# A change to a kernel

A Trainium2 kernel in Tile. Each change is traced through the code before it is run; then its result is given, and at the end why.

## The inputs

From the reference program:

~~~python
D_MODEL = 1024
BATCH = 1
SEQ = 2048
DEPTH = 1
HEAD_DIM = D_MODEL // 16
ATTN_HEADS = 6
ATTN_WIDTH = ATTN_HEADS * HEAD_DIM
ATTN_PATTERNS = ((128, 1), (512, 4), (2048, 16))
HEADS_PER_PATTERN = ATTN_HEADS // len(ATTN_PATTERNS)
CONV_GROUPS = 4
CONV_WIDTH = CONV_GROUPS * HEAD_DIM
CONV_TAPS = 31
LRU_HEADS = 6
LRU_WIDTH = LRU_HEADS * HEAD_DIM
LRU_CONV_TAPS = 4
LRU_C = 8.0
MIX_WIDTH = ATTN_WIDTH + CONV_WIDTH + LRU_WIDTH
D_FF = 4 * D_MODEL
RMS_EPS = 1e-6
LN_EPS = 1e-5
Q0 = 0
K0 = Q0 + ATTN_WIDTH
V0 = K0 + ATTN_WIDTH
CA0 = V0 + ATTN_WIDTH
CG0 = CA0 + CONV_WIDTH
LG0 = CG0 + CONV_WIDTH
LX0 = LG0 + LRU_WIDTH
IN_COLS = LX0 + LRU_WIDTH
kernel_name = "hymba_style_conv_dilattn_rglru_block"
_drawn_inputs = setup_inputs
def setup_inputs(seed: int = 0) -> dict:
    key = jax.random.key(seed)
    ks = jax.random.split(key, 20)
    n = jax.random.normal
    f32 = jnp.float32
    x = n(ks[0], (BATCH, SEQ, D_MODEL), f32)
    norm1_g = 1.0 + 0.02 * n(ks[1], (DEPTH, D_MODEL), f32)
    w_in = n(ks[2], (DEPTH, D_MODEL, IN_COLS), f32) * D_MODEL ** -0.5
    conv_dw_w = n(ks[3], (DEPTH, CONV_TAPS, CONV_WIDTH), f32) * CONV_TAPS ** -0.5
    conv_dw_b = 0.02 * n(ks[4], (DEPTH, CONV_WIDTH), f32)
    conv_ln_g = 1.0 + 0.02 * n(ks[5], (DEPTH, CONV_WIDTH), f32)
    conv_ln_b = 0.02 * n(ks[6], (DEPTH, CONV_WIDTH), f32)
    lru_conv_w = n(ks[7], (DEPTH, LRU_CONV_TAPS, LRU_WIDTH), f32) * LRU_CONV_TAPS ** -0.5
    lru_conv_b = 0.02 * n(ks[8], (DEPTH, LRU_WIDTH), f32)
    blk = LRU_WIDTH // LRU_HEADS
    lru_wa = n(ks[9], (DEPTH, LRU_HEADS, blk, blk), f32) * blk ** -0.5
    lru_ba = 0.02 * n(ks[10], (DEPTH, LRU_WIDTH), f32)
    lru_wx = n(ks[11], (DEPTH, LRU_HEADS, blk, blk), f32) * blk ** -0.5
    lru_bx = 0.02 * n(ks[12], (DEPTH, LRU_WIDTH), f32)
    a_c = jax.random.uniform(ks[13], (DEPTH, LRU_WIDTH), f32, 0.9, 0.999)
    a0 = a_c ** (1.0 / LRU_C)
    lru_lambda = jnp.log(a0) - jnp.log1p(-a0)
    w_out = n(ks[14], (DEPTH, MIX_WIDTH, D_MODEL), f32) * MIX_WIDTH ** -0.5
    norm2_g = 1.0 + 0.02 * n(ks[15], (DEPTH, D_MODEL), f32)
    w_up = n(ks[16], (DEPTH, D_MODEL, D_FF), f32) * D_MODEL ** -0.5
    w_down = n(ks[17], (DEPTH, D_FF, D_MODEL), f32) * D_FF ** -0.5
    final_g = 1.0 + 0.02 * n(ks[18], (D_MODEL,), f32)
    return {"x": x, "norm1_g": norm1_g, "w_in": w_in, "conv_dw_w": conv_dw_w, "conv_dw_b": conv_dw_b,
            "conv_ln_g": conv_ln_g, "conv_ln_b": conv_ln_b, "lru_conv_w": lru_conv_w, "lru_conv_b": lru_conv_b,
            "lru_wa": lru_wa, "lru_ba": lru_ba, "lru_wx": lru_wx, "lru_bx": lru_bx, "lru_lambda": lru_lambda,
            "w_out": w_out, "norm2_g": norm2_g, "w_up": w_up, "w_down": w_down, "final_g": final_g}
def setup_inputs(seed=0):
    import zlib
    import numpy as np
    out = dict(_drawn_inputs(seed))
    spreads = {}
    factors = {'norm1_g': 5.126,
     'conv_dw_b': 31.836,
     'conv_ln_g': 59.464,
     'conv_ln_b': 64.0,
     'lru_ba': 21.866,
     'lru_bx': 43.41,
     'norm2_g': 10.456,
     'final_g': 25.334,
     'lru_conv_b': 5.156}
    for name, (base, spread) in spreads.items():
        noise = np.random.default_rng([zlib.crc32(name.encode()), seed]).standard_normal(out[name].shape)
        drawn = base * np.exp(spread * noise) if base else spread * noise
        out[name] = __import__('jax').numpy.asarray(drawn.astype(out[name].dtype))
    for name, factor in factors.items():
        out[name] = (out[name] * factor).astype(out[name].dtype)
    return out
~~~

## The kernel

This version passes the check below. Parts that the changes do not touch are left out, as marked.

~~~python
import numpy as np
import concourse.bass as bass
import concourse.tile as tile
from concourse import mybir
F32 = mybir.dt.float32
F32R = mybir.dt.float32r
AF = mybir.ActivationFunctionType
OP = mybir.AluOpType
PSUM = bass.MemoryType.PSUM
P = 128
D = 1024
S = 2048
HS = 1024
NB = 512
KT = D // P
F = 4096
HD = 64
# ... lines 18 to 20 left out
NSET = FT // 2
# ... lines 22 to 29 left out
Q_T, K_T, V_T, CA_T, CG_T, LG_T, LX_T = 0, 3, 6, 9, 11, 13, 16
MIX_ORDER = [3, 4, 5, 6, 7, 0, 1, 2]
COLUMN_ORDER = ([11, 9, 12, 10, 0, 3, -1, 1, 4, 2, 5, 16, 13, 17, 14, 18, 15],
                [11, 9, 12, 10, 0, 3, 1, 4, 2, 5, 16, 13, 17, -1, 14, 18, 15])
VW = 3 * P
A11, A12, A22, S1, S2, S3, S4, A21 = range(8)
IN_SHARE, OUT_SHARE, UP_SHARE, DOWN_SHARE = 1.15, 0.7, 1.0, 1.0
# ... lines 37 to 70 left out
def body(tc, xt, w_in, w_v, w_out, w_up, w_down, vecs, lru_wa, lru_wx, consts, g_row, out, out_rows):
# ... lines 72 to 94 left out
    def X(i):
        return rounded[i // 4][:, i % 4 * HS:(i % 4 + 1) * HS]
    def ring(tiles):
        at = [0]
# ... lines 99 to 102 left out
    slot = ring([X(i) for i in range(24)])
    wide_ring = ring([X(24 + i // 2)[:, i % 2 * NB:(i % 2 + 1) * NB] for i in range(8)])
    tmp_tile = ring([fp.tile([P, NB], F32, name=f"tmp{i}") for i in range(3)])
    raw_tile = ring([fp.tile([P, NB], F32, name=f"raw{i}") for i in range(5)])
    row_tile = ring([fp.tile([P, HS], F32, name=f"row{i}") for i in range(2)])
    def z_tile():
        return zp.tile([P, HS], F32, name="z", tag="Z")
    def wide_tile():
        return wp.tile([P, HS + 32], F32, name="wide", tag="W")
    def work(h):
        return wide_tile() if h == 0 else mtile()
    def mtile():
        return mp.tile([P, 544], F32, name="m", tag="M")
# ... lines 116 to 121 left out
    def main_bank():
        taken[0] += 1
        return pm.tile([P, NB], F32, name="mm", tag="mm")
    def mix_bank():
        return px.tile([P, NB], F32, name="mb", tag="mb")
    def conv_bank():
        return pc.tile([P, NB], F32, name="cb", tag="cb")
    def low():
        return tc.high_priority(offset=LOW)
    def first():
        return tc.high_priority()
    zscr = tc.dram_tile([6, P, S], F32, name="zscr")
    vscr = tc.dram_tile([S, VW], F32, name="vscr")
# ... lines 135 to 139 left out
    rscr = tc.dram_tile([S], F32, name="rscr")
# ... lines 141 to 148 left out
    out_w = tc.dram_tile([KT, P, HS], F32, name="out_w")
    cscr = tc.dram_tile([P, HS], F32, name="cscr")
    down_w = tc.dram_tile([2 * KT, P, NB], F32, name="down_w")
    ident = cst.tile([P, P], F32, name="ident")
# ... lines 153 to 162 left out
    rcol = [cst.tile([P, HS // P], F32, name=f"rcol{h}") for h in range(2)]
# ... lines 164 to 168 left out
    def v(name, i=0, n=1):
        at = VEC[name][0] + i
        return vec[:, at:at + n]
    def setup():
        for m, w in enumerate((lru_wa, lru_wx)):
            raw = wide_tile()[:, :3 * P]
            nc.gpsimd.memset(raw, 0.0)
            for t in range(3):
                for j in range(2):
                    nc.sync.dma_start(raw[j * HD:(j + 1) * HD, t * P + j * HD:t * P + (j + 1) * HD], w[2 * t + j])
            gh, gl = X(22)[:, m * 3 * P:(m + 1) * 3 * P], X(23)[:, m * 3 * P:(m + 1) * 3 * P]
            split(raw, gh, gl)
            for part, a in ((m, gh), (2 + m, gl)):
                nc.sync.dma_start(gates_w.rearrange("t p n -> p t n")[:, :, part * P:(part + 1) * P],
                                  a.bitcast(F32).rearrange("p (t n) -> p t n", t=3))
        zero = cst.tile([P, 32], F32, name="zero")
        nc.gpsimd.memset(zero, 0.0)
        for t in range(2):
            nc.sync.dma_start(uscr[t][:, 0:32], zero)
        for t in range(3):
            nc.sync.dma_start(lscr[t][:, 0:32], zero)
        lam = v("lru_lambda", 0, 3)
        w = [splus[:, 3 * i:3 * i + 3] for i in range(5)]
        nc.scalar.activation(w[0], lam, AF.Abs)
        nc.scalar.activation(w[0], w[0], AF.Exp, scale=-1.0)
        nc.vector.tensor_scalar(w[1], w[0], 2.0, None, op0=OP.add)
        nc.vector.reciprocal(w[1], w[1])
        nc.vector.tensor_tensor(w[0], w[0], w[1], OP.mult)
        nc.vector.tensor_tensor(w[1], w[0], w[0], OP.mult)
        nc.vector.memset(w[2], 1.0 / 19)
        for n in range(17, 0, -2):
            nc.vector.tensor_tensor(w[2], w[2], w[1], OP.mult)
            nc.vector.tensor_scalar(w[2], w[2], 1.0 / n, None, op0=OP.add)
        nc.vector.scalar_tensor_tensor(w[2], w[2], 2.0, w[0], op0=OP.mult, op1=OP.mult)
        nc.vector.tensor_scalar(w[3], lam, -1.0, 0.0, op0=OP.mult, op1=OP.max)
        nc.vector.tensor_add(w[2], w[2], w[3])
        nc.vector.tensor_scalar(w[3], w[2], 8.0, None, op0=OP.mult)
        nc.vector.tensor_scalar(w[4], w[2], -8.0, None, op0=OP.mult)
    def split(raw, h, l, scale=None):
        if scale is None:
            nc.scalar.copy(h, raw)
            nc.vector.tensor_sub(l, raw, h.bitcast(F32))
        else:
            nc.scalar.activation(h, raw, AF.Copy, scale=scale)
            nc.vector.scalar_tensor_tensor(l, raw, scale, h.bitcast(F32), op0=OP.mult, op1=OP.subtract)
    def load_w(src):
        n = src.shape[-1]
        raw = raw_tile()[:, :n]
        nc.sync.dma_start(raw, src)
        h, l = wide_ring()[:, :n], wide_ring()[:, :n]
        split(raw, h, l)
        return h, l
    def products(banks, w, n, a, first_, last_):
        wh, wl = w
        ah, al = a
        sl = slice(n * P, (n + 1) * P)
        for b, bank in enumerate(banks):
            cols = slice(b * NB, (b + 1) * NB)
            nc.tensor.matmul(bank, wh[:, sl], ah[:, cols], start=first_, stop=False)
        for b, bank in enumerate(banks):
            cols = slice(b * NB, (b + 1) * NB)
            nc.tensor.matmul(bank, wh[:, sl], al[:, cols], start=False, stop=False)
        for b, bank in enumerate(banks):
            cols = slice(b * NB, (b + 1) * NB)
            nc.tensor.matmul(bank, wl[:, sl], ah[:, cols], start=False, stop=last_)
    def sum_squares(sq, k, blk, src):
        cols = slice(blk * NB, (blk + 1) * NB)
        if k == 0:
            nc.scalar.activation(sq[:, cols], src, AF.Square)
        else:
            t = tmp_tile()
            nc.scalar.activation(t, src, AF.Square)
            nc.vector.tensor_add(sq[:, cols], sq[:, cols], t)
    def total(bank, ones, pair):
        h, l = pair
        with first():
            nc.tensor.matmul(bank, ones, h, start=True, stop=False)
            nc.tensor.matmul(bank, ones, l, start=False, stop=True)
    def quarter_mean(bank, pair):
        nc.tensor.matmul(bank, ones_cr, pair[0], start=True, stop=False)
        nc.tensor.matmul(bank, ones_cr, pair[1], start=False, stop=True)
    def groups(tiles, first_pair, last_pair):
        out_, i = [], 0
        n = len(tiles)
        if first_pair:
            out_.append(tiles[:3])
            i = 3
        stop = n - 2 if last_pair else n
        while i < stop:
            out_.append(tiles[i:i + 1])
            i += 1
# ... lines 260 to 328 stand in the diff
                zc = z[:, cols]
                if t < CA_T:
                    g = t % 3
                    src = bank
                    if g == 1:
                        zc = zc.rearrange("p (r s) -> p s r", r=4)
                        src = bank.rearrange("p (s r) -> p s r", r=4)
                        r = r.rearrange("p (s r) -> p s r", r=4)
                    elif g == 2:
# ... lines 338 to 356 stand in the diff
                gates[t - CG_T] = z
            elif t < LX_T:
                nc.scalar.activation(z, z, AF.Gelu_apprx_tanh)
# ... lines 360 to 408 stand in the diff
        return nc.gpsimd
    def until(h, *tiles):
        while not all((h, t) in ready for t in tiles):
            yield 0
    def landing(h):
        for _ in range(2 if h else 4):
            yield 0
    def conv_taps(t0, n, early, tiles=(0, 1)):
        tile_, q = wide_tile if early else mtile, nc.sync if early else nc.gpsimd
        us, ys = [], []
        for t in tiles:
            us.append(tile_())
            q.dma_start(us[-1][:, :n + 30], uscr[t][:, t0 + 2:t0 + n + 32])
            ys.append(tile_()[:, :n])
        yield from landing(0 if early else 1)
        for k in range(TAPS):
            for t, u, a in zip(tiles, us, ys):
                w = v("conv_dw_w", t * TAPS + k)
                if k == 0:
                    nc.vector.tensor_scalar(a, u[:, 0:n], w, v("conv_dw_b", t), op0=OP.mult, op1=OP.add)
                else:
                    nc.vector.scalar_tensor_tensor(a, u[:, k:k + n], w, a, op0=OP.mult, op1=OP.add)
# ... lines 431 to 435 left out
    def conv_norm(t0, yc, early):
        tile_, q = wide_tile if early else mtile, nc.gpsimd
        s = tile_()[:, :NB]
        nc.vector.tensor_add(s, yc[0], yc[1])
        pair = work_pair(0 if early else 1)
        split(s, *pair)
        yield 1.4
        yield 0
        bank = conv_bank()
        total(bank, ones_cr, pair)
# ... lines 446 to 449 left out
        nc.scalar.activation(s, yc[0], AF.Square)
        nc.scalar.activation(q0, yc[1], AF.Square)
        yield 1.4
        nc.vector.tensor_add(q0, q0, s)
        pair = work_pair(0 if early else 1)
        split(q0, *pair)
        yield 1.4
        yield 0
        bank = conv_bank()
        total(bank, ones_cr, pair)
        yield 0
        nc.scalar.activation(s, bank, AF.Sqrt, bias=eps_l)
# ... lines 462 to 486 left out
    def lru_mixer(h):
        n = HS if h == 0 else NB
        for t0 in range(h * HS, (h + 1) * HS, n):
            for t in range(3):
# ... lines 491 to 503 left out
                for c in range(0, n, NB):
# ... lines 505 to 508 left out
                    for m, (dst, name) in enumerate(((r, "lru_ba"), (i, "lru_bx"))):
                        bank = mix_bank() if h and m else conv_bank()
                        wh, wl = (gw[:, part * P:(part + 1) * P] for part in (m, 2 + m))
# ... lines 512 to 539 left out
    def fetch_keys(h, g, bt, half):
        load = attn_loads(h).dma_start
        c0 = h * HS + bt * NB + half * 256
        back = (P, NB, HS)[g]
        own = slice(c0, c0 + 256)
        lead = 0 if c0 < back else P if g == 0 else 256
        width = lead + 256
        raw = mtile()[:, :NB]
        for a in range(2):
            ap = slice(a * HD, (a + 1) * HD)
            load(raw[ap, :].rearrange("p (j n) -> p j n", j=2), zscr[Q_T + g][:, own].rearrange("(j p) n -> p j n", j=2))
        lows = []
        for j in range(2 if lead else 1):
            kl = mtile_r()[:, :width if lead else NB]
            lows.append(kl)
            rows = slice(j * HD, (j + 1) * HD)
            for a in range(2):
                dst = kl[a * HD:(a + 1) * HD, :].bitcast(F32)
                if g == 0 and lead:
                    load(dst, zscr[K_T + g][rows, c0 - lead:c0 + 256])
                elif lead:
                    at = c0 // back * back
                    src = zscr[K_T + g][rows, at - back:at + back].rearrange("p (b n) -> p b n", b=2)
                    load(dst.rearrange("p (b n) -> p b n", b=2), src[:, :, c0 - at:c0 - at + 256])
                else:
                    load(dst.rearrange("p (j n) -> p j n", j=2), zscr[K_T + g][:, own].rearrange("(j p) n -> p j n", j=2))
        vv = mtile()[:, :width]
        vc = slice(g * P, (g + 1) * P)
        if g == 0:
            load(vv.rearrange("p (b c) -> p b c", c=P), vscr[c0 - lead:c0 + 256, vc].rearrange("(b p) c -> p b c", p=P))
        else:
            for at, t in ((lead, 0),) + (((0, back),) if lead else ()):
                dst = vv[:, at:at + 256].rearrange("p (u c) -> p u c", u=2)
                if g == 1:
                    base = h * HS + bt * NB - t
                    src = vscr[base:base + NB, vc].rearrange("(s r) c -> s r c", r=4)
                    load(dst, src[:, 2 * half:2 * half + 2, :])
                else:
                    base = h * HS - t
                    src = vscr[base:base + HS, vc].rearrange("(s r e) c -> s r e c", r=8, e=2)
                    at_r = bt * 4 + half * 2
                    for e in range(2):
                        load(dst[e * HD:(e + 1) * HD], src[:, at_r:at_r + 2, e, :])
        return raw, lows, vv, lead
    def split_keys(raw, lows, vv, lead):
        qs = mtile_r()
        nc.scalar.copy(qs, raw)
        nc.vector.tensor_sub(qs[HD:, :], raw[HD:, :], qs[HD:, :].bitcast(F32))
        keys = []
        for kl in lows:
            kh = mtile_r()[:, :kl.shape[-1]]
            nc.scalar.copy(kh, kl.bitcast(F32))
            nc.vector.tensor_sub(kl, kl.bitcast(F32), kh.bitcast(F32))
            keys += [(kh, kl)] if lead else [(kh[:, j * 256:(j + 1) * 256], kl[:, j * 256:(j + 1) * 256]) for j in range(2)]
        return qs, keys, vv, lead
# ... lines 595 to 601 stand in the diff
        sets = [(g, bt, half) for g in range(3) for bt in range(2) for half in range(2)]
        t0 = h * HS
        def bias_of(g):
            b = mtile()[:, :NB]
            attn_loads(h).dma_start(b, consts[:, g * NB:(g + 1) * NB])
            return b
        bias = bias_of(0)
        got = fetch_keys(h, *sets[0])
        yield from landing(h)
        qs, keys, vv, lead = split_keys(*got)
        yield 1.8
        ob, outs, turn, done = None, None, None, []
        turned = []
        def batch_end(g, bt, ob):
            nonlocal outs
            if g < 2:
                o = mtile()[:, :NB]
                if g == 0:
                    copies = [lambda: nc.scalar.copy(o, ob)]
                else:
                    copies = [lambda: nc.scalar.copy(o.rearrange("p (s r) -> p r s", r=4), ob.rearrange("p (r s) -> p r s", r=4))]
                saves = [lambda: stores(h).dma_start(oscr[g][:, t0 + bt * NB:t0 + (bt + 1) * NB], o)]
            else:
                if bt == 0:
                    outs = [mtile()[:, :NB] for _ in range(2)]
                oo = ob.rearrange("p (r s) -> p r s", r=8)
                copies = [lambda b=b, o=outs[b]: nc.scalar.copy(
# ... lines 629 to 631 left out
            if bt == 1:
                saves.append(lambda: store_stats(h, g))
            done.extend((copies, saves))
        def run_done():
            if done:
                for f in done.pop(0):
                    f()
        def values():
            nonlocal ob
            if turned[0][2] == 0:
                ob = mix_bank()
            for g, bt, u, prev, before, own, p, vv in reversed(turned):
                sl = slice(u * P, (u + 1) * P)
                for at in ((0, before), (P, own)):
                    if at[0] or prev:
                        for j in range(2):
                            hp = slice(j * HD, (j + 1) * HD)
                            c = slice(at[1] + j * HD, at[1] + (j + 1) * HD)
                            q = slice(j * 256 + at[0], j * 256 + at[0] + P)
# ... lines 651 to 656 left out
        for n, (g, bt, half) in enumerate(sets):
            for uu in range(2):
# ... lines 659 to 664 left out
                unit = g * 8 + bt * 4 + u
# ... lines 666 to 671 left out
                for j in range(2):
# ... lines 673 to 680 left out
                    src = sc if prev else sc[:, have:have + P]
# ... lines 682 to 699 left out
                def turn(g=g, bt=bt, u=u, prev=prev, before=before, own=own, sb=sb, vv=vv):
# ... lines 701 to 711 left out
                if uu and n + 1 < len(sets):
                    qs, keys, vv, lead = split_keys(*got)
# ... lines 714 to 734 left out
    def combine(h):
# ... lines 736 to 769 left out
        held = []
# ... lines 771 to 774 left out
        for b, g in parts:
            c = slice(t0 + b * NB, t0 + (b + 1) * NB)
            w = mtile()[:, :NB]
            for j in range(2):
                loads(h).dma_start(w[j * HD:(j + 1) * HD, :], wscr[g][j:j + 1, c].to_broadcast([HD, NB]))
            o = mtile()[:, :NB]
            loads(h).dma_start(o, oscr[g][:, c])
            held.append((c, g, w, o))
            yield 0
            yield 0
            if len(held) == 3:
# ... lines 786 to 788 left out
        while held:
# ... lines 790 to 792 left out
    def mixers(h):
        if h:
            yield from attention(h)
            yield from combine(h)
            yield from conv_rest(HS)
            yield from lru_mixer(h)
        else:
            yield from until(0, -1, Q_T, K_T)
            yield from attention(0)
            yield from until(0, "conv", *range(LG_T, LX_T + 3))
            yield from lru_mixer(0)
            yield from combine(0)
    def convolutions():
        yield from conv_whole(0, HS, True)
        ready.add((0, "conv"))
        yield from until(1, CA_T, CG_T)
        yield from conv_ahead(HS)
    aside, filler, chores, credit = [None], [None], [], [0.0]
    def chore():
        if chores and next(chores[0], chores) is chores:
            chores.pop(0)
    mains, seen = {}, [0]
    held_engines = (mybir.EngineType.PE, mybir.EngineType.DVE, mybir.EngineType.Activation)
    def step(gen):
        if gen[0] is None:
            return 0
        traced = nc.cur_bb.bb.instructions
        for i in traced[seen[0]:]:
            mains[i.engine] = i
# ... lines 822 to 828 stand in the diff
        if cost is None:
            gen[0] = None
        return cost or 0
    def tick(share):
        chore()
        credit[0] = min(credit[0] + share, 2.0 * share)
        if credit[0] <= 0:
            return
        cost = step(aside)
        credit[0] -= cost or step(filler)
    def hi(i):
        return X(i)[:, :NB]
    def lo(i):
        return X(i)[:, NB:]
    def f32(a):
        return a.bitcast(F32)
    def halves(raw, h, l):
        nc.scalar.copy(h, raw)
        nc.vector.tensor_sub(l, raw, f32(h))
# ... lines 848 to 858 left out
    def act_split(m, n):
        i = ACTS[m] + n
        halves(f32(lo(i)), hi(i), lo(i))
    def out_pair(w, pairs):
        if w in (2, 3):
            return X(20 + 2 * w), X(21 + 2 * w)
        i = w % 4 * 2
        return pairs[i:i + 2]
    def out_load(w, pairs):
        nc.sync.dma_start(f32(out_pair(w, pairs)[1]), out_w[CHANNELS[w]])
    def out_split(w, pairs):
        wh, wl = out_pair(w, pairs)
        halves(f32(wl), wh, wl)
    def out_matmuls(n, pairs, banks, ks):
        m, w = out_at(n)
        wh, wl = out_pair(w, pairs)
        bank = banks[n % 4]
        b0 = ACTS[m]
        for k in ks:
            sl = slice(k * P, (k + 1) * P)
            nc.tensor.matmul(bank, wh[:, sl], hi(b0 + k), start=k == 0, stop=False)
            nc.tensor.matmul(bank, wh[:, sl], lo(b0 + k), start=False, stop=False)
            nc.tensor.matmul(bank, wl[:, sl], hi(b0 + k), start=False, stop=k == KT - 1)
    def out_first(pairs):
        out_load(0, pairs)
# ... lines 884 to 894 stand in the diff
            out_load(3, pairs)
        for n0, n1 in ((0, 2), (2, 4), (4, 5), (5, 8)):
            act_load(h, 0, n0, n1)
    def low_tiles(h):
        lp = pool(f"low{h}", 1, side="right", reuse_waits="tile")
        wraw = lp.tile([P, 4 * NB], F32, name="wraw")
        more = [lp.tile([P, HS], F32R, name=f"pair{5 + i}") for i in range(3)]
        plain = lp.tile([P, 3 * NB], F32, name="low")
        rest = [lp.tile([P, NB], F32, name=f"low{i}") for i in range(13)]
        at = [wraw[:, i * NB:(i + 1) * NB] for i in range(4)] + [plain[:, i * NB:(i + 1) * NB] for i in range(3)] + rest
        return wraw, plain, at, more
    class Weights:
        def __init__(self, wraw, plain, at, pairs):
            self.wraw, self.plain, self.at, self.pairs = wraw, plain, at, pairs
        def load(self, f):
            at = self.at
            nc.sync.dma_start(at[2], w_up[f][:, 2 * NB:3 * NB])
            nc.sync.dma_start(at[0], w_up[f][:, 0:NB])
            nc.sync.dma_start(at[4 + f % 2 * 2], w_up[f][:, NB:2 * NB])
# ... lines 914 to 918 left out
        def first(self):
            halves(self.wraw[:, :HS], self.pairs[0], self.pairs[1])
# ... lines 921 to 930 left out
        def of(self, i, f):
            if i == 4:
                return self.pairs[6][:, :NB], self.pairs[6][:, NB:]
            n, c = {1: (0, 0), 6: (0, 1), 7: (2, 0), 5: (2, 1)}.get(i, (4, (i + f + 1) % 2))
            return [self.pairs[n + j][:, c * NB:(c + 1) * NB] for j in range(2)]
    def sp_order():
        queued, mark = [], [len(nc.cur_bb.bb.instructions)]
        def in_order():
            for i in nc.cur_bb.bb.instructions[mark[0]:]:
                if i.engine == mybir.EngineType.SP:
                    if queued:
                        tc.add_manual_dep(i, queued[-1].name, mybir.DependencyInfo(
# ... lines 943 to 946 left out
    def outproj(h, wts, banks, begun):
        at, pairs = wts.at, wts.pairs
        e_at = [mtile()[:, :NB] for _ in range(4)] if h else at[16:19]
        es = len(e_at)
        sq, sqt = (at[12], at[14]), at[19]
# ... lines 952 to 957 left out
        def residual(n):
            m, d, tok = where(n)
            nc.sync.dma_start(e_at[n % es], xt[d][:, tok])
        def evac(n):
            m, d, tok = where(n)
            k, e = d % 4, e_at[n % es]
            t = tiles[k]
            g = t[{(1, 0): A21, (1, 1): A22, (0, 0): A11, (0, 1): A12}[m, d // 4]]
            nc.scalar.activation(g, e, AF.Copy, scale=v("norm2_g", d))
            nc.sync.dma_start(xscr[d][:, tok], e)
            if d == 0:
                nc.scalar.activation(sq[m], e, AF.Square)
            else:
                nc.scalar.activation(sqt, e, AF.Square)
                nc.vector.tensor_add(sq[m], sq[m], sqt)
            if g is t[A22]:
                nc.sync.dma_start(ascr[k], g)
                nc.vector.tensor_add(t[S1], t[A21], g)
                if k < 2:
                    split_op(S1, k, t[S1])
            elif g is t[A11]:
                split_op(A11, k, g)
                nc.vector.tensor_sub(t[A21], g, t[A21])
                split_op(S3, k, t[A21])
                nc.vector.tensor_sub(g, t[A22], t[A21])
                split_op(S2, k, g)
            elif g is t[A12]:
                nc.vector.tensor_sub(t[A11], g, t[A11])
                if k < 2:
                    split_op(A12, k, g)
                    split_op(S4, k, t[A11])
        if not begun:
            out_second(h, pairs)
        in_order = sp_order()
# ... lines 992 to 1029 left out
    def up(h, wts, banks, rest, prologue):
        sq, tiles = rest
        at = wts.at
# ... lines 1033 to 1035 left out
        def product(i, f, bank, fresh):
            wh, wl = wts.of(i, f)
# ... lines 1038 to 1066 left out
        for f in range(NSET + 1):
            last = f == NSET - 1
# ... lines 1069 to 1117 left out
            elif not f:
                means = [(mtile_r(), mtile_r()) for m in range(2)]
# ... lines 1120 to 1166 left out
    def down_steps(h):
# ... lines 1168 to 1181 left out
        def t_load(t):
            n, kp = divmod(t, 8)
            i = PRODUCTS[n]
            def block(dst, a, b):
                rows = slice(16 * a + 2 * kp, 16 * a + 2 * kp + 2)
# ... lines 1187 to 1233 left out
    def down(h, steps, banks, hooks):
# ... lines 1235 to 1238 left out
        rp = pool(f"late{h}", 1, side="right", reuse_waits="tile")
        z0, z1 = (rp.tile([P, 4 * NB], F32, name=f"z{i}") for i in range(2))
        mrow = rp.tile([P, HS], F32, name="mrow")
        sq = {m: rp.tile([P, NB], F32, name=f"sum{m}") for m in (1, 0)}
# ... lines 1243 to 1250 left out
        def tok(m):
# ... lines 1252 to 1268 left out
        def finish(m, zs, load=None):
# ... lines 1270 to 1278 left out
            pair = mtile_r(), mtile_r()
# ... lines 1280 to 1302 left out
        def turn(bank, z, c):
# ... lines 1304 to 1369 left out
        def evac(i, j):
            if i == 1:
                nc.scalar.copy(part(u, j), banks[j])
            elif i == 7:
                nc.scalar.copy(part(vv, j), banks[j])
            elif i == 6:
                nc.vector.tensor_add(part(u, j), part(u, j), banks[j])
            else:
                z = {2: z0, 4: z1, 5: z0, 3: vv}[i]
                nc.vector.tensor_add(part(z, j), part(z, j), banks[j])
                if h and i == 5:
                    nc.vector.tensor_add(part(vv, j), part(vv, j), banks[j])
# ... lines 1382 to 1409 left out
        in_order = sp_order()
        for g in range(56):
            n, kp = divmod(g, 8)
# ... lines 1413 to 1416 left out
            if n == 6:
                hooks(kp)
            for x in range(8):
                j, kk = divmod(x, 2) if edge else (x % 4, x // 4)
# ... lines 1421 to 1425 left out
                elif kp == 7 and kk:
                    with first():
                        evac(i, j)
                if x in (3, 7) and (kp, x) not in ((7, 7), (0, 3)):
                    tick(DOWN_SHARE)
            if kp == 7:
                if i == 6:
                    nc.vector.tensor_add(vv, vv, u)
                elif i == 2:
                    chores.append(squares(0, z0, True))
                    nc.scalar.dma_start(yscr[:, :, tok(0)].rearrange("j p n -> p j n"), three(z0))
                elif i == 4:
                    chores.append(squares(1, z1, True))
                elif i == 5:
                    chores.append(finish(1, (z1, z0)))
            in_order()
        if h:
            return iter(())
        def again():
            nc.gpsimd.dma_start(three(z1), yscr[:, :, tok(0)].rearrange("j p n -> p j n"))
        return finish(0, (z1, vv), again)
# ... lines 1447 to 1477 stand in the diff
    seen[0] = len(nc.cur_bb.bb.instructions)
    main = pool("banks", 1, PSUM, reuse_waits="tile")
    banks = [main.tile([P, NB], F32, name=f"bank{i}") for i in range(4)]
    banks = banks[taken[0] % 4:] + banks[:taken[0] % 4]
    begun = 0
    for h in range(2):
        wraw, plain, at, more = low_tiles(h)
        pairs = pairs + more
        wts = Weights(wraw, plain, at, pairs)
        rest = outproj(h, wts, banks, begun)
        steps = down_steps(h)
# ... lines 1489 to 1491 left out
        def hooks(kp):
            if kp == 0:
                while aside[0] is not None:
                    tick(1e9)
            elif h == 0 and kp == 1:
                close("early0")
                nb = pool("xb1", 1, reuse_waits="tile")
                rounded[6] = nb.tile([P, 4 * HS], F32R, name="rounded7")
                state_["pairs"] = left_pairs(1)
            elif h == 0 and kp == 2:
                out_load(0, state_["pairs"])
            elif h == 0:
                for n0, n1 in ((), ((0, 2),), ((2, 4),), ((4, 5), (5, 6)), ((6, 8),), ())[kp - 2]:
                    act_load(1, 1, n0, n1)
                if kp in (3, 5, 6):
                    out_load({3: 1, 5: 2, 6: 3}[kp], state_["pairs"])
                if kp > 3:
                    act_split(1, 2 * kp - 8)
                    act_split(1, 2 * kp - 7)
                if kp == 5:
                    out_split(0, state_["pairs"])
        tail = down(h, steps, banks, hooks)
        close(f"second{h}")
        if h:
            while chores:
# ... lines 1517 to 1519 left out
        else:
            pairs = state_["pairs"]
            out_matmuls(0, pairs, banks, range(KT))
            out_second(1, pairs)
            while chores:
                chore()
            for _ in range(4):
# ... lines 1527 to 1570 left out
~~~

## The check

Each version is built for the chip and then run in the instruction-level simulator with its race detector on. The run must end, and the outputs must be finite and agree with the reference within bounds. A version can fail by a data race, a semaphore race, a deadlock, NaN or inf, wrong values, a read of memory that it has not written, or a refusal by the build. The simulator fills memory that was never written with NaN and refuses most reads of bytes that still belong to an earlier tile. Tile gives a tile its slot at its first write; tiles of one tag take their slots in the order in which the code first writes them, while other ready work may be reordered; a deadlock over slots is found when the kernel is built.

## Change 1, to the kernel above

~~~diff
--- before.py
+++ after.py
@@ -260,69 +260,114 @@
         if last_pair:
             out_.append(tiles[stop:])
         return out_
-    def project(src, group, acts, nk, evac, hook=None):
-        banks = [[main_bank() if i < 2 else mix_bank() for _ in range(2)] for i in range(len(group))]
-        w = {}
-        if not len(acts):
-            acts.between = lambda: w.update({0: load_w(src(group[0], 0))})
-        for k in range(nk):
-            while len(acts) < k + 1:
-                acts.more()
-            if hook is not None and k == hook[0]:
-                hook[1]()
-            for i, t in enumerate(group):
-                if k % 4 == 0 and (k or i not in w):
-                    w[i] = load_w(src(t, k // 4))
-                products(banks[i], w[i], k % 4, acts[k], k == 0, k == nk - 1)
-                tick(IN_SHARE)
-            while len(acts) < (min(k + 2, nk) if k < 4 else nk):
-                acts.more()
-        for i, t in enumerate(group):
-            evac(t, banks[i])
     last_x = [None]
     ready = set()
-    def inproj(h, after):
-        sq = row_tile()
-        class Acts(list):
-            between = None
-            def more(self):
-                k = len(self)
-                hh, ll = slot(), slot()
-                for blk in range(2):
+    in_order = [False]
+    def in_projections(hooks):
+        slots, units, begin = [], [], []
+        for h in range(2):
+            begin.append(len(slots))
+            for grp in groups(COLUMN_ORDER[h], h == 0, True):
+                for c0 in (0, 4) if grp[0] < 0 else (0,):
+                    now = {}
+                    for k in range(KT):
+                        for t in grp:
+                            if t < 0 or k % 4 == 0:
+                                q = slice(k // 4 * NB, (k // 4 + 1) * NB)
+                                src = w_v[k] if t < 0 else w_in[t if t < V_T else t - 3][:, q]
+                                units.append(dict(src=src, first=len(slots), lead=2 if t < 0 else 4))
+                                now[t] = units[-1]
+                            now[t]["last"] = len(slots)
+                            slots.append((h, grp, c0, k, t, now[t]))
+        turn = begin[1]
+        todo, at = [], 0
+        for n, u in enumerate(units):
+            at = max(at, u["first"] - u["lead"], units[n - 4]["last"] + 1 if n >= 4 else 0)
+            assert at <= u["first"]
+            def load(u=u):
+                raw = raw_tile()[:, :u["src"].shape[-1]]
+                nc.sync.dma_start(raw, u["src"])
+                return raw
+            def consume(raw, u=u):
+                n = raw.shape[-1]
+                u["pair"] = wide_ring()[:, :n], wide_ring()[:, :n]
+                split(raw, *u["pair"])
+            todo.append([at, len(todo), at - u["lead"] - 2, load, consume])
+        sq, r1 = row_tile(), row_tile()
+        acts = [[(slot(), slot()) for _ in range(KT)] for h in range(2)]
+        xw = [wide_tile() for _ in range(KT)]
+        def x_load(k):
+            for c in (slice(0, NB), slice(NB, HS)) if k == 0 else (slice(0, HS),):
+                last_x[0] = nc.sync.dma_start(xw[k][:, c], xt[k][:, c])
+                if k == 0 and c.start == 0:
+                    pump(0)
+        def x_whole(k):
+            hh, ll = acts[0][k]
+            x = xw[k][:, :HS]
+            for c in (slice(0, NB), slice(NB, HS)) if k == 0 else (slice(0, HS),):
+                split(x[:, c], hh[:, c], ll[:, c], v("norm1_g", k))
+                if k == 0 and c.start == 0:
+                    consume_next()
+            if k == 0:
+                nc.scalar.activation(sq, x, AF.Square)
+            else:
+                nc.scalar.activation(x, x, AF.Square)
+                nc.vector.tensor_add(sq, sq, x)
+        for k in range(KT):
+            for blk in range(2):
+                i = 2 * k + blk
+                at = turn + (4 * i - 40 if k < 4 else 2 * i - 24 if k < 6 else (0, 2, 3, 5)[i - 12])
+                def load(k=k, blk=blk):
+                    raw = raw_tile()
+                    nc.sync.dma_start(raw, xt[k][:, HS + blk * NB:HS + (blk + 1) * NB])
+                    return raw
+                def consume(raw, k=k, blk=blk):
                     cols = slice(blk * NB, (blk + 1) * NB)
-                    raw = raw_tile()
-                    dma = nc.sync.dma_start(raw, xt[k][:, h * HS + blk * NB:h * HS + (blk + 1) * NB])
-                    if h == 0:
-                        last_x[0] = dma
+                    hh, ll = acts[1][k]
                     split(raw, hh[:, cols], ll[:, cols], v("norm1_g", k))
-                    with tc.high_priority(offset=-20 if h == 0 and k == 0 else 0):
-                        sum_squares(sq, k, blk, raw)
-                    if self.between is not None:
-                        self.between()
-                        self.between = None
-                self.append((hh, ll))
-        acts = Acts()
-        if h:
-            while len(acts) < KT:
-                acts.more()
-        cols_ = groups(COLUMN_ORDER[h], h == 0, True)
-        r1 = row_tile()
-        def norm():
+                    sum_squares(sq, k, blk, raw)
+                todo.append([at, len(todo), at - 6, load, consume])
+        todo.sort(key=lambda x: x[:2])
+        loaded = []
+        def pump(s):
+            while todo and len(loaded) < 5 and todo[0][2] <= s:
+                x = todo.pop(0)
+                loaded.append((x[0], x[4], x[3]()))
+        def consume_next():
+            at, do, raw = loaded.pop(0)
+            do(raw)
+        def means(h):
+            pairs = []
             for blk in range(2):
                 cols = slice(blk * NB, (blk + 1) * NB)
-                pair = [X((8 if h else 16) + i)[:, cols] for i in range(2)]
-                split(sq[:, cols], *pair)
-                bank = main_bank() if h else (mix_bank, conv_bank)[blk]()
-                quarter_mean(bank, pair)
+                pairs.append([X((8 if h else 16) + i)[:, cols] for i in range(2)])
+                split(sq[:, cols], *pairs[-1])
+            yield
+            for blk in range(2):
+                cols = slice(blk * NB, (blk + 1) * NB)
+                bank = mix_bank()
+                quarter_mean(bank, pairs[blk])
                 nc.scalar.activation(r1[:, cols], bank, AF.Sqrt, bias=eps_r, scale=MEAN)
+            yield
+            for blk in range(2):
+                cols = slice(blk * NB, (blk + 1) * NB)
                 nc.vector.reciprocal(r1[:, cols], r1[:, cols])
+            tok = slice(h * HS, (h + 1) * HS)
+            nc.gpsimd.dma_start(rscr[tok].rearrange("(a n) -> a n", a=1), r1[0:1, :])
+            rows = mtile()[0:8, 0:P]
+            nc.gpsimd.dma_start(rows, rscr[tok].rearrange("(c p) -> c p", p=P))
+            for _ in range(6):
+                yield
+            bank = mix_bank()
+            nc.tensor.transpose(bank[:, 0:HS // P], rows, ident[0:8, 0:8])
+            nc.scalar.copy(rcol[h], bank[:, :HS // P])
+            yield
         gates = {}
-        held = []
-        tok = slice(h * HS, (h + 1) * HS)
-        ptok = slice(32 + h * HS, 32 + (h + 1) * HS)
-        def evac(t, banks):
+        def evac(h, t, banks):
+            ready.add((h, t))
             z = z_tile()
-            ready.add((h, t))
+            tok = slice(h * HS, (h + 1) * HS)
+            ptok = slice(32 + h * HS, 32 + (h + 1) * HS)
             for b, bank in enumerate(banks):
                 cols = slice(b * NB, (b + 1) * NB)
                 r = r1[:, cols]
@@ -338,19 +383,16 @@
                         zc = z.rearrange("p (r s) -> p s r", r=16)[:, b * 32:(b + 1) * 32, :]
                         src = bank.rearrange("p (s r) -> p s r", r=16)
                         r = r.rearrange("p (s r) -> p s r", r=16)
-                    with first():
-                        if t < K_T:
-                            nc.vector.scalar_tensor_tensor(zc, src, HD ** -0.5, r, op0=OP.mult, op1=OP.mult)
-                        else:
-                            nc.vector.tensor_mul(zc, src, r)
+                    if t < K_T:
+                        nc.vector.scalar_tensor_tensor(zc, src, HD ** -0.5, r, op0=OP.mult, op1=OP.mult)
+                    else:
+                        nc.vector.tensor_mul(zc, src, r)
                 else:
-                    with first():
-                        nc.vector.tensor_mul(zc, bank, r)
-                    if CA_T <= t < CG_T:
-                        nc.vector.tensor_mul(zc, zc, gates[t - CA_T][:, cols])
+                    nc.vector.tensor_mul(zc, bank, r)
             if t < CA_T:
                 nc.sync.dma_start(zscr[t][:, tok], z)
             elif t < CG_T:
+                nc.vector.tensor_mul(z, z, gates[t - CA_T])
                 nc.sync.dma_start(uscr[t - CA_T][:, ptok], z)
             elif t < LG_T:
                 nc.scalar.activation(z, z, AF.Sigmoid)
@@ -360,49 +402,57 @@
                 nc.sync.dma_start(gscr[t - LG_T][:, tok], z)
             else:
                 nc.sync.dma_start(lscr[t - LX_T][:, ptok], z)
-        def project_v():
-            if h == 0:
-                nc.sync.dma_start(ident, consts[:, 6 * 256:])
-            nc.sync.dma_start(rscr[tok].rearrange("(a n) -> a n", a=1), r1[0:1, :])
-            rows = raw_tile()[0:8, 0:P]
-            nc.sync.dma_start(rows, rscr[tok].rearrange("(c p) -> c p", p=P))
-            bank = (main_bank if h else conv_bank)()
-            nc.tensor.transpose(bank[:, 0:HS // P], rows, ident[0:8, 0:8])
-            nc.scalar.copy(rcol[h], bank[:, :HS // P])
-            for c0 in range(0, HS // P, 4):
-                banks = [main_bank()[:, :VW] for _ in range(4)]
-                for k in range(KT):
-                    wh, wl = load_w(w_v[k])
-                    ah, al = acts[k]
-                    for i, bank in enumerate(banks):
-                        c = slice((c0 + i) * P, (c0 + i + 1) * P)
-                        nc.tensor.matmul(bank, ah[:, c], wh, start=k == 0, stop=False)
-                        nc.tensor.matmul(bank, ah[:, c], wl, start=False, stop=False)
-                        nc.tensor.matmul(bank, al[:, c], wh, start=False, stop=k == KT - 1)
-                    tick(1.5 * IN_SHARE)
-                for i, bank in enumerate(banks):
-                    c = c0 + i
-                    if i % 2 == 0:
-                        z = z_tile()
-                    o = z[:, i % 2 * NB:i % 2 * NB + VW]
-                    nc.vector.tensor_scalar(o, bank, rcol[h][:, c:c + 1], None, op0=OP.mult)
-                    nc.sync.dma_start(vscr[h * HS + c * P:h * HS + (c + 1) * P, :], o)
-        for n, grp in enumerate(cols_):
-            after(n)
-            if grp[0] < 0:
-                project_v()
-                ready.add((h, -1))
-                continue
-            src = lambda t, q: w_in[t if t < V_T else t - 3][:, q * NB:(q + 1) * NB]
-            if n == 0 and h == 0:
-                project(src, grp, acts, KT, evac, (KT - 2, norm))
-            elif n == 0:
-                project(src, grp, acts, KT, lambda t, b_: held.append((t, b_)))
-                norm()
-                for t, b_ in held:
-                    evac(t, b_)
+        def evac_v(h, c0, banks):
+            for i, bank in enumerate(banks):
+                c = c0 + i
+                if i % 2 == 0:
+                    z = z_tile()
+                o = z[:, i % 2 * NB:i % 2 * NB + VW]
+                nc.vector.tensor_scalar(o, bank, rcol[h][:, c:c + 1], None, op0=OP.mult)
+                nc.sync.dma_start(vscr[h * HS + c * P:h * HS + (c + 1) * P, :], o)
+        pump(-99)
+        for k in range(KT):
+            x_load(k)
+            pump(0)
+        pump(0)
+        norms = {15 + begin[0]: means(0), 7 + turn: means(1)}
+        norm, banks, late = None, {}, []
+        for s, (h, grp, c0, k, t, unit) in enumerate(slots):
+            norm = norms.get(s, norm)
+            if norm is not None:
+                next(norm, None)
+            if s < 14 and (s == 0 or s % 2):
+                x_whole((s + 1) // 2)
+            while loaded and loaded[0][0] <= s:
+                consume_next()
+                pump(s)
+            pump(s)
+            hooks(s, begin, len(slots), h, grp, k, t)
+            if k == 0:
+                banks[t] = [main_bank() if i < 4 and (len(grp) < 3 or t != grp[2]) else mix_bank() for i in range(4 if t < 0 else 2)]
+            if t < 0:
+                wh, wl = unit["pair"]
+                ah, al = acts[h][k]
+                for i, bank in enumerate(banks[t]):
+                    c = slice((c0 + i) * P, (c0 + i + 1) * P)
+                    bank = bank[:, :VW]
+                    nc.tensor.matmul(bank, ah[:, c], wh, start=k == 0, stop=False)
+                    nc.tensor.matmul(bank, ah[:, c], wl, start=False, stop=False)
+                    nc.tensor.matmul(bank, al[:, c], wh, start=False, stop=k == KT - 1)
             else:
-                project(src, grp, acts, KT, evac)
+                products(banks[t], unit["pair"], k % 4, acts[h][k], k == 0, k == KT - 1)
+            if k == KT - 1 and t < 0:
+                evac_v(h, c0, [bank[:, :VW] for bank in banks[t]])
+                if c0:
+                    ready.add((h, -1))
+            elif k == KT - 1 and h and s < turn + KT:
+                late.append((h, t, banks[t]))
+            elif k == KT - 1 and t == grp[-1]:
+                for i in grp:
+                    evac(h, i, banks[i])
+            if late and s == turn + 10:
+                evac(*late.pop())
+            tick(IN_SHARE * (1.5 if t < 0 else 1.0))
     def loads(h):
         return nc.gpsimd
     def stores(h):
@@ -595,7 +645,7 @@
     def attention(h):
         queued = []
         def chain(i):
-            if queued:
+            if queued and not in_order[0]:
                 tc.add_manual_dep(i.ins, queued[-1].name, mybir.DependencyInfo(
                     mybir.DependencyClass.NoSync, mybir.DependencyReason.DATA), reason="chain")
             queued.append(i.ins)
@@ -822,7 +872,7 @@
         at = len(traced)
         cost = next(gen[0], None)
         for i in traced[at:]:
-            if i.engine in held_engines and i.engine in mains:
+            if i.engine in held_engines and i.engine in mains and not in_order[0]:
                 tc.add_manual_dep(i, mains[i.engine].name, mybir.DependencyInfo(
                     mybir.DependencyClass.NoSync, mybir.DependencyReason.DATA), reason="step")
         seen[0] = len(traced)
@@ -884,11 +934,10 @@
         out_load(1, pairs)
         for n0, n1 in ((0, 2), (2, 4), (4, 5), (5, 8)):
             act_load(0, 1, n0, n1)
-        last_act = next(i for i in reversed(nc.cur_bb.bb.instructions) if i.engine == mybir.EngineType.Activation)
-        with tc.issue_after(last_act):
-            out_split(0, pairs)
-            for n in range(KT):
-                act_split(1, n)
+    def out_ready(pairs):
+        out_split(0, pairs)
+        for n in range(KT):
+            act_split(1, n)
     def out_second(h, pairs):
         if not h:
             out_load(2, pairs)
@@ -1447,31 +1496,34 @@
     def run(gen):
         for _ in gen:
             pass
-    def during_first(n):
-        if n == 1:
-            with tc.issue_after(last_x[0].ins):
-                setup()
-        elif n == 2:
-            aside[0], filler[0] = mixers(0), convolutions()
-    inproj(0, during_first)
     def left_pairs(h):
         bp = pool(f"pairs{h}", 1, reuse_waits="tile")
         return [bp.tile([P, HS], F32R, name=f"pair{i}") for i in range(5)]
     pairs = []
-    def between(n):
-        if n in (4, 6, 8, 10):
-            with tc.issue_after(next(i for i in reversed(nc.cur_bb.bb.instructions) if i.engine == mybir.EngineType.Activation)):
-                i = n // 2 - 2
-                nc.scalar.dma_start(out_w[2 * i:2 * i + 2], w_out[2 * i:2 * i + 2])
-                nc.scalar.dma_start(down_w[4 * i:4 * i + 4], w_down[4 * i:4 * i + 4, :, 0:NB])
-        elif n == len(COLUMN_ORDER[1]) - 2:
+    def hooks(s, begin, n, h, grp, k, t):
+        if s == 3 * KT:
+            nc.gpsimd.dma_start(ident, consts[:, 6 * 256:])
+        elif s == 3 * KT + 2:
+            setup()
+        elif s == 4 * KT:
+            aside[0], filler[0] = mixers(0), convolutions()
+        i, r = divmod(s - begin[1] - 4 * KT, 2 * KT)
+        if 0 <= i < 4 and r == 0:
+            nc.scalar.dma_start(out_w[2 * i:2 * i + 2], w_out[2 * i:2 * i + 2])
+            nc.scalar.dma_start(down_w[4 * i:4 * i + 4], w_down[4 * i:4 * i + 4, :, 0:NB])
+        if s == n - KT:
             while aside[0] is not None or filler[0] is not None:
                 tick(1e9)
             credit[0] = 0.0
             close("wide")
             pairs.extend(left_pairs(0))
             out_first(pairs)
-    inproj(1, between)
+    engines = mybir.EngineType
+    in_order[0] = True
+    with tc.manual_schedule(engines={engines.PE, engines.DVE, engines.Activation, engines.SP, engines.Pool}):
+        in_projections(hooks)
+        out_ready(pairs)
+    in_order[0] = False
     close("pmain", "z", "plain")
     aside[0] = mixers(1)
     next(aside[0])
~~~

### Trace

1. Hunks in order.
 - `project` and `inproj` give way to `in_projections(hooks)`: a flat `slots` list, weight `units`, a `todo` list, `acts` on `X(0..23)`, `xw` on tag "W", shared `sq` and `r1`, and a generator `means(h)` that uses `mix_bank`, `mtile`, `rscr`, `ident` and `rcol`.
 - `evac` takes `h`, loses `first()`, and multiplies the gates once over the whole of `z`.
 - `project_v` goes, and its `ident` load goes with it. `evac_v` and the slot loop replace it.
 - `chain` and `step` skip their manual edges while `in_order[0]` is set.
 - `out_ready` is split off from `out_first`.
 - `hooks` loads `ident`, runs `setup`, starts the mixers, copies weights and closes "wide". All of it sits under `manual_schedule` for PE, DVE, Activation, SP and Pool.

2. Slots and units. The first group is `tiles[:3]` = 11, 9, 12, k-major, so slots 0..23 with `s = 3k + i`. Units 0, 1, 2 have first 0, 1, 2 and last 9, 10, 11. Units 3, 4, 5 have first 12, 13, 14 and `at` 8, 10, 11, because `units[n - 4]["last"] + 1` gives 10 and 11 for the last two. `wide_ring` has 8 halves, which is four pairs, so unit 4 takes unit 0's pair at slot 10, after its last use at 9. The assert holds. For a V group each unit lasts one slot with lead 2, and the ring distance of four also holds.

3. Are raw tiles consumed in time? `pump(-99)` loads nothing, since the smallest issue point is 0 - 4 - 2 = -6. After the first half of `xw[0]`, `pump(0)` loads units 0..2. `x_whole(0)` consumes unit 0, and the slot-0 `while` consumes units 1 and 2. At most 5 are loaded, matching five raw tiles, and each load is in `at` order with issue before `at`. This holds for the middle trips too.

4. Activations. `x_whole(k)` for k ≥ 1 runs at s = 2k - 1, and its first use is s = 3k: 1 against 3, and 13 against 21. For h = 1, `acts[1][0..3]` are X16..X23 and `acts[1][4..7]` are X0..X7. X0 and X1 are rewritten from turn - 8. The last pair covers turn - 16..turn - 1 with two slots per k, so k = 0 was last read at turn - 15. For k = 7 the writes fall at turn + 3 and turn + 5, and the read at turn + 7. These are in order.

5. Could SP stall on `xw` if tag "W" has fewer than eight slots? The pool's size is left out. With three slots or more, a waiting `x_load(k)` needs an older `x_whole`, whose weight loads are already ahead on SP, so no cycle forms from the printed lines.

6. PSUM banks of the first group. Tiles 11 and 9 take four main banks, and tile 12 takes two from `mix_bank`. The old `norm` already took a third mix bank while the third tile held two, so at least three exist. `means(0)` takes one for block 0, and block 1 takes it again after the Sqrt, which Activation reaches without needing anything later on PE. That follows a free-pool allocation, and no circular wait shows.

7. Now `means(0)` trip by trip. `norms` has key `15 + begin[0]` = 15, and `next(norm, None)` runs at the top of each slot from then on.
 - s = 15: `split` of `sq`, first yield.
 - s = 16: `quarter_mean` and Sqrt, second yield.
 - s = 17: reciprocal, the two gpsimd DMAs through `rscr` into `rows`, and the first of `for _ in range(6): yield`.
 - s = 18, 19, 20, 21, 22: yields two to six.
 - s = 23: the loop ends and `nc.tensor.transpose(bank[:, 0:HS // P], rows, ident[0:8, 0:8])` is issued, then `nc.scalar.copy(rcol[h], ...)`.
 `rows` is written before it is read.

8. Who writes `ident` before slot 23? The old write, `nc.sync.dma_start(ident, consts[:, 6 * 256:])` in `project_v` under `h == 0`, is removed. The new one is in `hooks`: `if s == 3 * KT: nc.gpsimd.dma_start(ident, ...)`, and 3 * KT = 24. Within a slot, `next(norm, None)` also precedes `hooks(...)`. So the read at slot 23 comes one slot before the only printed write at slot 24. Is the yield count off by one? The first `next` on a new generator runs to its first yield at s = 15 itself; eight resumptions (s = 15..22) consume 2 + 6 yields, and the ninth, s = 23, reaches the transpose. The count stands.

9. What does that order mean for the machine? Dependencies follow trace order, so the transpose has no write of `ident` to wait for; the later DMA becomes a write after that read. `manual_schedule` keeps PE in program order, and nothing makes PE wait for Pool's later load. The transpose is a matmul with `ident` as an operand, as the Trainium skill's TensorE page states (`out = in.T @ identity`). Its identity bytes are unwritten, NaN in the simulator. Lines 153 to 162 and 164 to 168 are left out, yet the earlier code loaded `ident` itself just before its first use, so no other writer shows.

10. Effect: `rcol[0]` would take the bad values, and `evac_v` would scale every V row of the first half by them. The read itself is already the fault. For h = 1 the order is sound, since `ident` is long loaded.

11. Remaining places. `means(1)` starts at turn + 7, with the last `sum_squares` at turn + 5. The reciprocal comes at turn + 9 and `evac(*late.pop())` at turn + 10. Tile 11 and tile 9 hold four main banks until then, and no more are asked before turn + 16. `setup` at s = 26 uses X22 and X23, which `acts[1][3]` takes only at turn - 16. `out_ready` after the loop follows the loads in `out_first`. Slot pressure of tags "M" and "Z" under fixed order cannot be formed from the printed lines.

12. Weighing: the read of `ident` at slot 23 before its load at slot 24 holds on every schedule. A deadlock over unseen pool sizes is only possible. The forecast is a read of unwritten memory, met first at the `means(0)` transpose.

Verdict before the run: it reads memory that it has not written, or goes out of bounds (chance of passing: 5 in 100).

### Result

The version read memory that it had not written, or went out of bounds.

~~~text
RuntimeError: Attempt to read data for sbuf tensor ident_127 (id: 23) accessed memory that's uninitialized
~~~

## Trying a fix

Step 8 of the trace found this fault: `ident_127` in the message is the tile named `ident`, read by the `means(0)` transpose at slot 23, while the changed `hooks` loads it at 3 * KT = 24. The load must precede slot 23 in traced order; slot KT = 8 supplies that.

~~~diff
--- before.py
+++ after.py
@@ -1502,5 +1502,5 @@
     pairs = []
     def hooks(s, begin, n, h, grp, k, t):
-        if s == 3 * KT:
+        if s == KT:
             nc.gpsimd.dma_start(ident, consts[:, 6 * 256:])
         elif s == 3 * KT + 2:
~~~

At slot 8 the Pool queue takes the `ident` load before the `rscr` DMAs of slot 17, so the transpose at slot 23 depends on a real write. The load reads only `consts` and needs no ring tile. The branches of `hooks` stay disjoint. What remains possible is a second fault hidden behind this one. Chance of passing: 77 in 100.

The patched version passed the check.

The run confirms that the order of the `ident` load and the transpose was the fault, and that no other one stops the check; the patched version was not run on a chip. The patch cures the fault: the transpose now has a load to wait for. It gives up only the late place of that load. Keeping slot 24 and adding two yields to `means` would also order them, untested, since V starts at slot 48.

## Why change 1 failed

A version can fail by a read of memory that it has not written: that is the check's own rule. Tile tracks dependencies in the order traced, so a later write orders nothing before the read. Before the change, `project_v` traced the load ahead of the transpose.

A chip would be harmed too (not run): with `in.T @ identity`, leftover bytes would corrupt `rcol[0]` and, through `evac_v`, V rows of the first half, unless they happened to hold the identity.

The trace in hindsight. The forecast was right. Steps 7 and 8 decided it, and a recount gives the same numbers.

Step 9 leaned on left-out lines for the absence of another writer of `ident`, and on a guess about how `manual_schedule` orders PE; the message confirms that no earlier write existed.

Step 5 (size of tag "W") and step 11 (slots of "M" and "Z") stayed open because the pool sizes are left out. The failing version got as far as an executed read, so no slot deadlock stopped its build, and the patched version, which keeps these allocations, passed.

To carry over. When a straight-line phase becomes a generator resumed once per slot and a constant's load moves to a slot-keyed hook, count the yields to the slot of the first read and check that the load is traced before that read; within one slot the order of the calls decides.
